# A change to a kernel

A Trainium2 kernel in Tile for eight cores. Each change is traced through the code before it is run; then its result is given, and at the end why.

## The inputs

From the reference program:

~~~python
D_MODEL = 1024
BATCH = 1
SEQ = 512
DEPTH = 1
D_MIX = D_MODEL
CONV_W = D_MIX // 4
LRU_W = (D_MIX - CONV_W) // 2
GLA_V = D_MIX - CONV_W - LRU_W
CONV_K = 31
LRU_CONV_K = 4
LRU_BLOCKS = 6
LRU_BW = LRU_W // LRU_BLOCKS
LRU_C = 8.0
GLA_HEADS = 4
GLA_DV = GLA_V // GLA_HEADS
GLA_DK = GLA_DV // 2
GLA_RANK = 16
GLA_TAU = 16.0
GLA_CHUNK = 64
IN_WIDTH = 2 * CONV_W + 2 * LRU_W + 2 * GLA_HEADS * GLA_DK + GLA_V + GLA_RANK + GLA_V
N_GROUPS = 4
EXPERTS_PER_GROUP = 4
TOP_K = 2
D_EXPERT = D_MODEL // 2
EPS = 1e-6
kernel_name = "hybrid_conv_rglru_gla_hmoe_adaln"
~~~

The reference program's inputs, by name, type and shape, before any split over the cores:

~~~text
x: bfloat16 [1, 512, 1024]
c: bfloat16 [1, 1024]
w_ada: bfloat16 [1, 1024, 6144]
b_ada: bfloat16 [1, 6144]
g_mix: bfloat16 [1, 1024]
w_in: bfloat16 [1, 1024, 2448]
conv_dw_w: bfloat16 [1, 31, 256]
conv_dw_b: bfloat16 [1, 256]
conv_ln_g: bfloat16 [1, 256]
conv_ln_b: bfloat16 [1, 256]
lru_conv_w: bfloat16 [1, 4, 384]
lru_conv_b: bfloat16 [1, 384]
lru_w_a: bfloat16 [1, 6, 64, 64]
lru_b_a: bfloat16 [1, 384]
lru_w_i: bfloat16 [1, 6, 64, 64]
lru_b_i: bfloat16 [1, 384]
lru_lam: bfloat16 [1, 384]
gla_w_gate: bfloat16 [1, 16, 192]
gla_b_gate: bfloat16 [1, 192]
gla_norm_g: bfloat16 [1, 384]
w_out: bfloat16 [1, 1024, 1024]
g_ffn: bfloat16 [1, 1024]
w_route_group: bfloat16 [1, 1024, 4]
b_route_group: bfloat16 [1, 4]
w_route_expert: bfloat16 [1, 4, 1024, 4]
b_route_expert: bfloat16 [1, 4, 4]
w_gate: bfloat16 [1, 4, 4, 1024, 512]
w_up: bfloat16 [1, 4, 4, 1024, 512]
w_down: bfloat16 [1, 4, 4, 512, 1024]
g_final: bfloat16 [1024]
~~~

## The kernel

This version passes the check below.

~~~python
from contextlib import ExitStack
import ml_dtypes
import numpy as np
from concourse import bass, mybir
from concourse.expressions import smin
BF = mybir.dt.bfloat16
F32 = mybir.dt.float32
F16 = mybir.dt.float16
ACT = mybir.ActivationFunctionType
ALU = mybir.AluOpType
AX = mybir.AxisListType
ET = mybir.EngineType
A8 = ("core_a", "core_b", "hbm")
RG = [list(range(8))]
EPS = 1e-6
NLE = "natural_log_exp_and_others"
EXO = "exp_and_others"
def input_shard_spec():
    exp = (None, ("core_a", "core_b"), "hbm", None, None)
    return {
        "w_ada": (None, A8, None),
        "c": (None, A8),
        "w_gate": exp,
        "w_up": exp,
        "w_down": exp,
    }
def _consts():
    p = np.arange(128)
    ident = (p[:, None] == p[None, :]).astype(np.float32)
    upper = (p[:, None] < p[None, :]).astype(np.float32)
    iota = np.broadcast_to(p[None, :], (128, 128)).astype(np.float32)
    tri = (p[:, None] <= p[None, :]).astype(np.float32)
    chm = ((p[:, None] % 32) == np.arange(32)[None, :]).astype(np.float32)
    sel = np.zeros((128, 4, 64), np.float32)
    for a in range(4):
        for q in range(128):
            sel[q, a, a * 16 + q % 16] = 1.0
    pair = (p[:, None] // 32 == p[None, :] // 32).astype(np.float32)
    rest = np.concatenate([upper, iota, tri, chm, sel.reshape(128, 256), pair], axis=1)
    return ident.astype(ml_dtypes.bfloat16), rest.astype(ml_dtypes.bfloat16)
def kernel(tc, ins, outs):
    nc = tc.nc
    V, S, G, T, SP = nc.vector, nc.scalar, nc.gpsimd, nc.tensor, nc.sync
    out = outs[0]
    c_id, c_rest = _consts()
    ident_d = nc.inline_tensor(c_id, name="kc_ident")
    rest_d = nc.inline_tensor(c_rest, name="kc_rest")
    def act(o, i, f, **kw):
        return S.activation(out=o, in_=i, func=f, **kw)
    def ts(eng, o, i, s1, s2, op0, op1=None, **kw):
        if op1 is None:
            return eng.tensor_scalar(out=o, in0=i, scalar1=s1, scalar2=None, op0=op0, **kw)
        return eng.tensor_scalar(out=o, in0=i, scalar1=s1, scalar2=s2, op0=op0, op1=op1, **kw)
    def stt(o, i, s, i1, op0, op1, **kw):
        return V.scalar_tensor_tensor(out=o, in0=i, scalar=s, in1=i1, op0=op0, op1=op1, **kw)
    def tt(eng, o, a, b, op):
        return eng.tensor_tensor(out=o, in0=a, in1=b, op=op)
    def exchange(o, i, stream=None, **kw):
        with tc.collective(replica_groups=RG, shared_outs=[o], sems=1, stream=stream) as cc:
            (sem,) = cc.sems
            inc = cc.remote_dma_broadcast_einops(o, i, remote_sem=sem, **kw)
            cc.wait_inc(sem, inc, acquire=[o])
    A2A = dict(rearrange="R (a p) S f -> S (R p) a f", sizes=dict(p=16))
    es = ExitStack()
    with es:
        sb = es.enter_context(tc.sbuf_pool(name="sb", bufs=1))
        es.enter_context(tc.manual_schedule(engines={ET.PE, ET.Activation, ET.DVE, ET.SP, ET.Pool}))
        def tl(shape, dt, name):
            return sb.tile(shape, dt, name=name)
        es0 = ExitStack()
        p0 = es0.enter_context(tc.sbuf_pool(name="ph0", bufs=1))
        def t0(shape, dt, name):
            return p0.tile(shape, dt, name=name)
        ps1 = ExitStack()
        pp = ps1.enter_context(tc.psum_pool(name="pp1", bufs=1, reuse_waits="tile"))
        def pt(shape, dt, tag, bufs=1):
            return pp.tile(shape, dt, name=tag, tag=tag, bufs=bufs)
        ccol = tl([128, 1], BF, "ccol")
        G.dma_start(out=ccol[:], in_=ins["c"][0].rearrange("(p o) -> p o", o=1))
        S.preload_act_table_set(NLE)
        wa = tl([128, 6144], BF, "wa")
        wad = ins["w_ada"][0]
        ident = tl([128, 128], BF, "ident")
        S.dma_start(out=ident[:], in_=ident_d[:])
        x_sb = t0([128, 4, 1024], BF, "x_sb")
        xd = ins["x"][0]
        for j in range(2):
            SP.dma_start(out=wa[:, 1024 * j:1024 * j + 1024], in_=wad[:, 1024 * j:1024 * j + 1024])
        for a in range(4):
            SP.dma_start(out=x_sb[:, a, :], in_=xd[a * 128:(a + 1) * 128, :])
        rows2 = tl([56, 128], BF, "rows2")
        S.dma_start(out=rows2[0:48, :], in_=ins["b_ada"][0].rearrange("(j p) -> j p", p=128))
        S.dma_start(out=rows2[48:56, :], in_=ins["g_mix"][0].rearrange("(j p) -> j p", p=128))
        warm = tl([128, 512], BF, "warm")
        V.memset(warm[:], 0.0)
        kb = tl([128, 4], F32, "kb")
        for j, val in enumerate((1024 * EPS, 1e-18, 96 * EPS, EPS)):
            V.memset(kb[:, j:j + 1], val)
        onesf = tl([128, 128], F32, "onesf")
        V.memset(onesf[:], 1.0)
        onesb = tl([128, 128], BF, "onesb")
        V.memset(onesb[:], 1.0)
        wi = tl([128, 8, 432], BF, "wi")
        V.memset(wi[:, :, 240:256], 0.0)
        V.memset(wi[:, :, 176:192], 0.0)
        rows1 = tl([42, 64], BF, "rows1")
        V.memset(rows1[:], 0.0)
        wgz = tl([64, 48], BF, "wgz")
        V.memset(wgz[:], 0.0)
        def rsq(o, i, col, n):
            act(o, i, ACT.Ln, bias=kb[0:n, col:col + 1])
            act(o, o, ACT.Exp, scale=-0.5)
        def warmup(tag, n, bufs=1):
            pw_ = pt([128, 512], F32, tag, bufs)
            for j in range(n):
                T.matmul(pw_[:], warm[:, 0:128], warm[:], start=True, stop=True)
        warmup("pA", 9)
        bulk = []
        def after(d, prev):
            tc.add_manual_dep(d.ins, prev.ins.name,
                              mybir.DependencyInfo(mybir.DependencyClass.Sync, mybir.DependencyReason.DATA),
                              reason="bulk loads leave room for exchanges")
        def load(o, i, behind=None):
            d = SP.dma_start(out=o, in_=i)
            if behind is not None:
                after(d, behind)
            elif len(bulk) >= 6:
                after(d, bulk[-6])
            bulk.append(d)
            return d
        gpid = G.partition_id()
        gblk = G.snap(smin(gpid, 5))
        ghead = G.snap(gpid // 2)
        G.dma_start(out=rows1[0:4, :], in_=ins["lru_conv_w"][0][:, bass.ds(gblk * 64, 64)])
        pid = SP.partition_id()
        blk = SP.snap(smin(pid, 5))
        head = SP.snap(pid // 2)
        wv = ins["w_in"][0].rearrange("(k p) c -> p k c", p=128)
        segs = [
            (0, 64, blk * 64 + 512), (64, 64, blk * 64 + 896),
            (256, 32, pid * 32), (288, 32, pid * 32 + 256), (320, 48, pid * 48 + 2064), (368, 16, None),
            (128, 48, head * 48 + 1280), (192, 48, head * 48 + 1472),
            (384, 48, pid * 48 + 1664),
        ]
        for o, w, src in segs:
            sl = slice(2048, 2064) if src is None else bass.ds(src, w)
            load(wi[:, :, o:o + w], wv[:, :, sl])
        lw = tl([64, 2, 64], BF, "lw")
        SP.dma_start(out=lw[:, 0, :], in_=ins["lru_w_a"][0][bass.ds(blk, 1), :, :].rearrange("b i j -> (b i) j"))
        SP.dma_start(out=lw[:, 1, :], in_=ins["lru_w_i"][0][bass.ds(blk, 1), :, :].rearrange("b i j -> (b i) j"))
        SP.dma_start(out=wgz[48:64, :], in_=ins["gla_w_gate"][0][:, bass.ds(head * 48, 48)])
        rows3 = tl([15, 128], BF, "rows3")
        SP.dma_start(out=rows3[12:15, :], in_=ins["gla_norm_g"][0].rearrange("(r a p) -> a r p", a=3, p=16))
        SP.dma_start(out=rows3[0:8, :], in_=ins["g_ffn"][0].rearrange("(j p) -> j p", p=128))
        SP.dma_start(out=rows3[8:10, :], in_=ins["conv_ln_g"][0].rearrange("(r a p) -> a r p", a=2, p=16))
        SP.dma_start(out=rows3[10:12, :], in_=ins["conv_ln_b"][0].rearrange("(r a p) -> a r p", a=2, p=16))
        rest = tl([128, 800], BF, "rest")
        SP.dma_start(out=rest[:], in_=rest_d[:])
        upper, iota, tri, chm = rest[:, 0:128], rest[:, 128:256], rest[:, 256:384], rest[:, 384:416]
        sel = rest[:, 416:672].rearrange("p (a m) -> p a m", a=4)
        pair = rest[:, 672:800]
        for j in range(2, 6):
            load(wa[:, 1024 * j:1024 * j + 1024], wad[:, 1024 * j:1024 * j + 1024])
        xo = tl([64, 1024], BF, "xo")
        load(xo[:], xd[bass.ds(pid * 64, 64), :])
        wr = tl([128, 8, 20], BF, "wr")
        load(wr[:, :, 0:4], ins["w_route_group"][0].rearrange("(k p) g -> p k g", p=128))
        for g in range(4):
            load(wr[:, :, 4 + 4 * g:8 + 4 * g],
                         ins["w_route_expert"][0, g].rearrange("(k p) e -> p k e", p=128))
        rb = tl([1, 20], BF, "rb")
        load(rb[:, 0:4], ins["b_route_group"][:, :])
        load(rb[:, 4:20], ins["b_route_expert"][:, :, :].rearrange("l g e -> l (g e)"))
        wo = tl([128, 9, 1024], BF, "wo")
        wod = ins["w_out"][0]
        for a in range(2):
            load(wo[:, a, :], wod[0:256, :].rearrange("(r a p) d -> a r p d", a=2, p=16)[a])
        for a in range(4):
            load(wo[0:96, 2 + a, :], wod[256:640, :].rearrange("(r a p) d -> a r p d", a=4, p=16)[a])
        for a in range(3):
            load(wo[:, 6 + a, :], wod[640:1024, :].rearrange("(r a p) d -> a r p d", a=3, p=16)[a])
        gfB = tl([64, 1024], BF, "gfB")
        load(gfB[:], ins["g_final"].rearrange("(o d) -> o d", o=1).to_broadcast([64, 1024]))
        wg = tl([128, 2, 8, 512], BF, "wg")
        wu = tl([128, 2, 8, 512], BF, "wu")
        wd = tl([128, 2, 4, 1024], BF, "wd")
        def load_up(e, behind=None):
            for w_, nm in ((wg, "w_gate"), (wu, "w_up")):
                for h in range(4):
                    load(w_[:, e, 2 * h:2 * h + 2, :],
                         ins[nm][0, 0, e].rearrange("(k p) f -> p k f", p=128)[:, 2 * h:2 * h + 2, :],
                         behind=bulk[-3] if behind is None and e else behind)
                    behind = None
        def load_down(e, behind=None):
            for h in range(4):
                load(wd[:, e, h:h + 1, :],
                     ins["w_down"][0, 0, e].rearrange("(k p) f -> p k f", p=128)[:, h:h + 1, :], behind=behind)
        load_up(0)
        load_down(0)
        cf = tl([128, 4], F32, "cf")
        cc2 = tl([128, 2], BF, "cc2")
        ts(V, cf[:, 0:1], ccol[:], -1.0, 80.0, ALU.mult, ALU.min)
        act(cf[:, 0:1], cf[:, 0:1], ACT.Exp)
        ts(V, cf[:, 1:2], cf[:, 0:1], 1.0, None, ALU.add)
        V.reciprocal(cf[:, 1:2], cf[:, 1:2])
        tt(V, cf[:, 2:3], cf[:, 1:2], ccol[:], ALU.mult)
        V.tensor_copy(cc2[:, 0:1], cf[:, 2:3])
        tt(V, cc2[:, 1:2], cf[:, 2:3], cc2[:, 0:1], ALU.subtract)
        identf = tl([128, 128], F32, "identf")
        part = tl([128, 48], F32, "part")
        pall1 = tl([128, 8, 16], F32, "pall1")
        pall2 = tl([128, 8, 32], F32, "pall2")
        modc = tl([128, 48], F32, "modc")
        pm = pt([128, 16, 2], F32, "pB")
        for j in range(16):
            T.matmul(pm[:, j, :], wa[:, j * 128:(j + 1) * 128], cc2[:], start=True, stop=True)
        warmup("pA", 3)
        V.tensor_reduce(out=part[:, 0:16], in_=pm[:], axis=AX.X, op=ALU.add)
        exchange(pall1[:], part[:, 0:16], stream="m1", repeat="R p f -> S p R f")
        cols2 = tl([128, 56], F32, "cols2")
        pc2 = pt([128, 56], BF, "pB")
        T.transpose(pc2[:], rows2[:], ident[0:56, 0:56])
        warmup("pA", 5)
        for j, nm in enumerate(["lru_conv_b", "lru_b_a", "lru_b_i", "lru_lam"]):
            G.dma_start(out=rows1[4 + j:5 + j, :], in_=ins[nm][:, bass.ds(gblk * 64, 64)])
        G.dma_start(out=rows1[8:9, 0:48], in_=ins["gla_b_gate"][:, bass.ds(ghead * 48, 48)])
        G.dma_start(out=rows1[9:10, 0:48], in_=ins["gla_norm_g"][:, bass.ds(gpid * 48, 48)])
        G.dma_start(out=rows1[10:41, 0:32], in_=ins["conv_dw_w"][0][:, bass.ds(gpid * 32, 32)])
        G.dma_start(out=rows1[41:42, 0:32], in_=ins["conv_dw_b"][:, bass.ds(gpid * 32, 32)])
        ss = tl([128, 4], F32, "ss")
        rinv = tl([128, 4], F32, "rinv")
        junk = t0([128, 1024], BF, "junk")
        junk2 = t0([128, 1024], BF, "junk2")
        dg = t0([128, 2, 4, 128], BF, "dg")
        def sqsum(eng, a):
            if eng is V:
                stt(junk2[:], x_sb[:, a, :], 1.0, x_sb[:, a, :], ALU.mult, ALU.mult, accum_out=ss[:, a:a + 1])
            else:
                act(junk[:], x_sb[:, a, :], ACT.Square, accum_out=ss[:, a:a + 1])
        def diags(b):
            for a in range(b, b + 2):
                stt(dg[:, 1, a, :], ident[:], rinv[:, a:a + 1], dg[:, 0, a, :], ALU.mult, ALU.subtract)
        sqsum(S, 0)
        sqsum(V, 1)
        sqsum(S, 2)
        V.tensor_copy(cols2[:], pc2[:])
        g32 = tl([128, 8], F32, "g32")
        ts(V, g32[:], cols2[:, 48:56], 32.0, None, ALU.mult)
        sqsum(V, 3)
        rsq(rinv[:, 0:2], ss[:, 0:2], 0, 128)
        for a in range(2):
            act(dg[:, 0, a, :], ident[:], ACT.Copy, scale=rinv[:, a:a + 1])
        rsq(rinv[:, 2:4], ss[:, 2:4], 0, 128)
        for a in range(2, 4):
            act(dg[:, 0, a, :], ident[:], ACT.Copy, scale=rinv[:, a:a + 1])
        diags(0)
        s1 = tl([128, 8], F32, "s1")
        V.tensor_reduce(out=modc[:, 0:16], in_=pall1[:].rearrange("p r f -> p f r"), axis=AX.X, op=ALU.add)
        tt(V, modc[:, 0:16], modc[:, 0:16], cols2[:, 0:16], ALU.add)
        stt(s1[:], modc[:, 8:16], 1.0, g32[:], ALU.add, ALU.mult)
        diags(2)
        def xn_part(px, k, a):
            for j in range(2):
                T.matmul(px[:, a * 128:(a + 1) * 128], x_sb[:, a, k * 128:(k + 1) * 128], dg[:, j, a, :],
                         start=j == 0, stop=j == 1)
        xns = [pt([128, 512], F32, "xn", 4) for k in range(4)]
        xns += [pt([128, 512], F32, "pC"), pt([128, 512], F32, "pV")]
        for k0, k1 in ((0, 4), (4, 6)):
            for b in range(2):
                for k in range(k0, k1):
                    for a in range(2 * b, 2 * b + 2):
                        xn_part(xns[k], k, a)
        def xnorm(k):
            px = pt([128, 512], F32, "xn", 4)
            for a in range(4):
                xn_part(px, k, a)
            return px
        cols1 = tl([64, 42], F32, "cols1")
        pairf = tl([128, 128], F32, "pairf")
        upf = tl([128, 128], F32, "upf")
        hf = [t0([128, 512], F32, f"hf{i}") for i in range(4)]
        hh = tl([128, 8, 512], BF, "hh")
        hl = tl([128, 8, 512], BF, "hl")
        lruw = tl([64, 2, 64], F32, "lruw")
        wgf = tl([64, 48], F32, "wgf")
        hb = tl([128, 1], F32, "hb")
        sp4 = tl([64, 8], F32, "sp4")
        wcol = tl([128, 8], F32, "wcol")
        wdg = tl([128, 8, 32], F16, "wdg")
        def params():
            ts(V, hb[0:64, :], cols1[:, 5:6], 0.5, None, ALU.mult)
            ts(V, hb[64:128, :], cols1[:, 6:7], 0.5, None, ALU.mult)
            act(sp4[:, 0:1], cols1[:, 7:8], ACT.Abs)
            act(sp4[:, 1:2], sp4[:, 0:1], ACT.Exp, scale=-1.0)
            act(sp4[:, 2:3], sp4[:, 1:2], ACT.Ln, bias=1.0)
            ts(V, sp4[:, 3:4], cols1[:, 7:8], -1.0, 0.0, ALU.mult, ALU.max)
        def params2():
            tt(V, sp4[:, 3:4], sp4[:, 3:4], sp4[:, 2:3], ALU.add)
            ts(V, sp4[:, 7:8], cols1[:, 8:9], -1.0, None, ALU.mult)
            ts(V, sp4[:, 4:5], sp4[:, 3:4], 4.0, None, ALU.mult)
            ts(V, sp4[:, 5:6], sp4[:, 3:4], -4.0, None, ALU.mult)
            ts(V, sp4[:, 6:7], sp4[:, 3:4], -8.0, None, ALU.mult)
        def proj(dst, c0, k):
            for j, hx in enumerate((hh, hl)):
                T.matmul(dst[:], wi[:, k, c0:c0 + 128], hx[:, k, :], start=k == 0 and j == 0, stop=k == 7 and j == 1)
        LAG = 3
        for k in range(8):
            t = hf[k % 4]
            act(t[:], xns[k][:], ACT.Identity, scale=s1[:, k:k + 1], bias=modc[:, k:k + 1])
            (G if k % 4 else V).tensor_copy(hh[:, k, :], t[:])
            tt(V, hl[:, k, :], t[:], hh[:, k, :], ALU.subtract)
            if k + 6 < 8:
                xns.append(xnorm(k + 6))
            if k == 0:
                pA = pt([128, 512], F32, "pA")
            if k == 4:
                pC = pt([128, 512], F32, "pC")
                pV = pt([128, 4, 48], F32, "pV")
            proj(pA, 0, k)
            if k == 4:
                pc1 = pt([64, 42], BF, "pB")
                T.transpose(pc1[:], rows1[:], ident[0:42, 0:42])
            if k >= 4:
                proj(pC, 256, k - 4)
        act(cols1[:], pc1[:], ACT.Copy)
        G.tensor_copy(identf[:], ident[:])
        pB = pt([128, 512], F32, "pB")
        params()
        S.preload_act_table_set(EXO)
        G.tensor_copy(lruw[:], lw[:])
        G.tensor_copy(wgf[:], wgz[:])
        es0.close()
        es1 = ExitStack()
        p1 = es1.enter_context(tc.sbuf_pool(name="ph1", bufs=1, reuse_waits="tile"))
        def t1(shape, dt, name):
            return p1.tile(shape, dt, name=name)
        u4 = t1([128, 544], F16, "u4")
        G.memset(u4[:], 0.0)
        xb = t1([64, 512], F32, "xb")
        xb2 = t1([128, 512], F32, "xb2")
        ysq = t1([64, 512], F32, "ysq")
        qg = t1([64, 512], F32, "qg")
        ga = t1([48, 512], F32, "ga")
        gst = t1([48, 512], F32, "gst")
        def conv4(j):
            d = 3 - j
            stt(xb[:, d:512], pA[0:64, 0:512 - d], cols1[:, j:j + 1], xb[:, d:512], ALU.mult, ALU.add)
        def projv(a):
            for k in range(8):
                for j, hx in enumerate((hh, hl)):
                    T.matmul(pV[:, a, :], hx[:, k, a * 128:(a + 1) * 128], wi[:, k, 384:432],
                             start=k == 0 and j == 0, stop=k == 7 and j == 1)
        for k in range(4, 8):
            proj(pC, 256, k)
        for k in range(2):
            proj(pB, 128, k)
        act(xb[:], pA[0:64, :], ACT.Identity, scale=cols1[:, 3:4], bias=cols1[:, 4:5])
        for j in range(3):
            conv4(j)
        params2()
        act(qg[:], pC[64:128, :], ACT.Copy)
        tC = t1([112, 512], F32, "tC")
        act(tC[:], pC[0:112, :], ACT.Tanh, scale=0.5)
        act(ysq[:], pA[64:128, :], ACT.Square, scale=(0.7978845608028654 * 0.044715) ** 0.5)
        stt(ysq[:], ysq[:], 0.7978845608028654, pA[64:128, :], ALU.add, ALU.mult)
        G.tensor_copy(xb2[64:128, :], xb[:])
        G.memset(wcol[96:128, 7:8], 0.0)
        for i in range(4):
            n = 8 if i < 3 else 7
            ts(G, wcol[32 * i:32 * i + 32, 0:n],
               cols1[0:32, 10 + i:10 + i + 4 * (n - 1) + 1:4], 0.5, None, ALU.mult)
        for g in range(8):
            ts(G, wdg[:, g, :], chm, wcol[:, g:g + 1], None, ALU.mult)
        yth = ysq
        act(yth[:], ysq[:], ACT.Tanh)
        pR = pt([128, 512], F32, "xn", 4)
        T.matmul(pR[:], lruw[:].rearrange("p g c -> p (g c)"), xb[:], start=True, stop=True)
        pG = pt([48, 512], F32, "xn", 4)
        T.matmul(pG[:], wgf[:], qg[:], start=True, stop=True)
        stt(u4[0:32, 30:542], tC[32:64, :], 1.0, pC[0:32, :], ALU.add, ALU.mult)
        for i in range(1, 4):
            V.tensor_copy(u4[32 * i:32 * i + 32, 30 - i:542 - i], u4[0:32, 30:542])
        thr = t1([128, 512], F32, "thr")
        act(thr[:], pR[:], ACT.Tanh, scale=0.5, bias=hb[:])
        tv = t1([64, 512], F32, "tv")
        act(tv[:], thr[0:64, :], ACT.Tanh, scale=sp4[:, 4:5], bias=sp4[:, 4:5])
        av = t1([64, 512], F32, "av")
        act(av[:], thr[0:64, :], ACT.Exp, scale=sp4[:, 5:6], bias=sp4[:, 5:6])
        S.preload_act_table_set(NLE)
        ts(V, gst[:], pG[:], cols1[0:48, 8:9], 0.0, ALU.add, ALU.min)
        stt(ga[:], gst[:], 2.0, pG[:], ALU.mult, ALU.subtract)
        act(ga[:], ga[:], ACT.Exp, bias=sp4[0:48, 7:8])
        act(ga[:], ga[:], ACT.Ln, bias=1.0)
        for k in range(2, 4):
            proj(pB, 128, k)
        pcv = pt([32, 512], F32, "xn", 4)
        for g in range(8):
            T.matmul(pcv[:], wdg[:, g, :], u4[:, 4 * g:4 * g + 512], start=g == 0, stop=g == 7)
        for k in range(4, 8):
            proj(pB, 128, k)
        m1 = t1([64, 512], F32, "m1")
        tt(V, m1[:], av[:], av[:], ALU.mult)
        stt(m1[:], m1[:], 1.0, tv[:], ALU.add, ALU.mult)
        yv = ysq
        stt(yv[:], yth[:], 1.0, pA[64:128, :], ALU.add, ALU.mult)
        ixb = t1([64, 512], F32, "ixb")
        stt(ixb[:], thr[64:128, :], 1.0, xb2[64:128, :], ALU.add, ALU.mult)
        act(m1[:], m1[:], ACT.Ln, bias=kb[0:64, 1:2])
        act(m1[:], m1[:], ACT.Exp, scale=0.5)
        msgC = t1([32, 512], F32, "msgC")
        act(msgC[:], pcv[:], ACT.Identity, bias=cols1[0:32, 41:42])
        rcs = t1([128, 2, 2, 64], F32, "rcs")
        rc = rcs[:, 0]
        exchange(rc, msgC[:].rearrange("q (s t) -> q s t", s=8), stream="c", **A2A)
        gB = gst
        V.tensor_tensor_scan(out=gB[:], data0=gst[:], data1=ga[:], initial=0.0, op0=ALU.add, op1=ALU.subtract)
        mid = gB[:, 63:448:128]
        gd = t1([48, 4, 128], F32, "gd")
        tt(V, gd[:], gB[:].rearrange("p (n c) -> p n c", c=128), mid.unsqueeze(2).to_broadcast([48, 4, 128]), ALU.subtract)
        gf = t1([48, 3], F32, "gf")
        tt(V, gf[:], gB[:, 191:448:128], gB[:, 63:320:128], ALU.subtract)
        gd2 = gd[:].rearrange("p n c -> p (n c)")
        gc = ga
        act(gc[:], gd2, ACT.Exp, scale=1.0 / 16.0)
        gr = t1([48, 512], F32, "gr")
        act(gr[:], gd2, ACT.Exp, scale=-1.0 / 16.0)
        act(gf[:], gf[:], ACT.Exp, scale=1.0 / 16.0)
        tt(V, m1[:], m1[:], ixb[:], ALU.mult)
        qin = ga
        stt(qin[:], pB[0:48, :], 48.0 ** -0.5, gc[:], ALU.mult, ALU.mult)
        kin = gr
        tt(V, kin[:], pB[64:112, :], gr[:], ALU.mult)
        for a in range(4):
            projv(a)
        pwm = pt([128, 512], F32, "xn", 4)
        def keep_warm(n):
            for j in range(n):
                T.matmul(pwm[:], warm[:, 0:128], warm[:], start=True, stop=True)
        keep_warm(4)
        psc = pt([128, 4, 128], F32, "xn", 4)
        pkt = pt([128, 4, 48], F32, "xn", 4)
        for n in range(4):
            sl = slice(128 * n, 128 * n + 128)
            T.matmul(psc[:, n, :], kin[:, sl], qin[:, sl], start=True, stop=True)
        for n in range(3):
            T.transpose(pkt[:, n, :], kin[:, 128 * n:128 * n + 128], identf[0:48, 0:48])
        hv = m1
        V.tensor_tensor_scan(out=hv[:], data0=av[:], data1=m1[:], initial=0.0, op0=ALU.mult, op1=ALU.add)
        vt = t1([128, 4, 48], F32, "vt")
        act(vt[:], pV[:], ACT.Copy)
        sc = t1([128, 4, 128], F32, "sc")
        tt(V, sc[:], psc[:], tri.unsqueeze(1).to_broadcast([128, 4, 128]), ALU.mult)
        pm2 = pt([128, 32, 2], F32, "xn", 4)
        def modulate(j0, j1):
            for j in range(j0, j1):
                T.matmul(pm2[:, j, :], wa[:, (16 + j) * 128:(17 + j) * 128], cc2[:], start=True, stop=True)
        act(rcs[:, 1], rc, ACT.Square)
        kt = t1([128, 3, 48], F32, "kt")
        act(kt[:], pkt[:, 0:3, :], ACT.Copy)
        keep_warm(2)
        pkv = pt([48, 3, 48], F32, "pB")
        for n in range(3):
            T.matmul(pkv[:, n, :], kt[:, n, :], vt[:, n, :], start=True, stop=True)
        pln = pt([128, 2, 64], F32, "xn", 4)
        for a in range(2):
            T.matmul(pln[:], onesf[:], rcs[:, :, a, :], start=a == 0, stop=a == 1)
        kvg = t1([48, 3, 48], F32, "kvg")
        tt(V, kvg[:], pkv[:], gf[:].unsqueeze(2).to_broadcast([48, 3, 48]), ALU.mult)
        for n in range(1, 3):
            stt(kvg[:, n, :], kvg[:, n - 1, :], gf[:, n:n + 1], kvg[:, n, :], ALU.mult, ALU.add)
        msgL = t1([64, 512], F32, "msgL")
        stt(msgL[:], hv[:], 0.25, yv[:], ALU.mult, ALU.mult)
        rL = t1([128, 4, 64], F32, "rL")
        mu = t1([128, 64], F32, "mu")
        ts(V, mu[:], pln[:, 0, :], 1.0 / 256, None, ALU.mult)
        var = t1([128, 64], F32, "var")
        tt(V, var[:], mu[:], mu[:], ALU.mult)
        stt(var[:], pln[:, 1, :], 1.0 / 256, var[:], ALU.mult, ALU.subtract)
        tt(V, rc, rc, mu[:].unsqueeze(1).to_broadcast([128, 2, 64]), ALU.subtract)
        exchange(rL[:], msgL[:].rearrange("q (s t) -> q s t", s=8), stream="l", **A2A)
        ogv = t1([48, 512], F32, "ogv")
        stt(ogv[:], tC[64:112, :], 1.0, pC[64:112, :], ALU.add, ALU.mult)
        rO = t1([128, 3, 64], F32, "rO")
        exchange(rO[:], ogv[:].rearrange("q (s t) -> q s t", s=8), stream="o", **A2A)
        po = pt([48, 512], F32, "xn", 4)
        for n in range(4):
            T.matmul(po[:, 128 * n:128 * n + 128], vt[:, n, :], sc[:, n, :], start=n == 0, stop=False)
        for n in range(1, 4):
            sl = slice(128 * n, 128 * n + 128)
            T.matmul(po[:, sl], kvg[:, n - 1, :], qin[:, sl], start=False, stop=n == 3)
        def split(n, nm):
            hi = tl([128, n, 64], F16, nm + "h")
            lo = tl([128, n, 64], F16, nm + "l")
            return hi, lo
        mxC, mxL, mxG = split(2, "mxC"), split(4, "mxL"), split(3, "mxG")
        def split_into(m, src):
            act(m[0][:], src, ACT.Copy)
            tt(V, m[1][:], src, m[0][:], ALU.subtract)
        msgG = t1([48, 512], F32, "msgG")
        act(msgG[:], po[:], ACT.Copy)
        rG = t1([128, 3, 64], F32, "rG")
        exchange(rG[:], msgG[:].rearrange("q (s t) -> q s t", s=8), stream="g", **A2A)
        act(mxL[0][:], rL[:], ACT.Copy)
        rsq(var[:], var[:], 3, 128)
        tt(V, mxL[1][:], rL[:], mxL[0][:], ALU.subtract)
        G.tensor_copy(pairf[:], pair)
        G.tensor_copy(upf[:], upper)
        ones16 = tl([128, 128], F16, "ones16")
        G.memset(ones16[:], 1.0)
        wrf = tl([128, 8, 20], F32, "wrf")
        G.tensor_copy(wrf[:], wr[:])
        rbf = tl([1, 20], F32, "rbf")
        G.tensor_copy(rbf[:], rb[:])
        pc3 = pt([128, 15], BF, "pV")
        T.transpose(pc3[:], rows3[:], ident[0:15, 0:15])
        cols3 = tl([128, 15], F32, "cols3")
        act(cols3[:, 0:12], pc3[:, 0:12], ACT.Copy)
        act(cols3[:, 12:15], pc3[:, 12:15], ACT.Copy, scale=0.5 * 96.0 ** 0.5)
        pxo = pt([128, 8, 64], BF, "pC")
        for k in range(8):
            T.transpose(pxo[:, k, :], xo[:, k * 128:(k + 1) * 128], ident[0:64, 0:64])
        xoT = t1([128, 8, 64], BF, "xoT")
        act(xoT[:], pxo[:], ACT.Copy)
        modulate(0, 32)
        V.tensor_reduce(out=part[:, 16:48], in_=pm2[:], axis=AX.X, op=ALU.add)
        exchange(pall2[:], part[:, 16:48], stream="m2", repeat="R p f -> S p R f")
        tt(V, rc, rc, var[:].unsqueeze(1).to_broadcast([128, 2, 64]), ALU.mult)
        for a in range(2):
            ts(V, rc[:, a, :], rc[:, a, :], cols3[:, 8 + a:9 + a], cols3[:, 10 + a:11 + a], ALU.mult, ALU.add)
        lth = t1([128, 2, 64], F32, "lth")
        ts(V, lth[:], rc, -1.0, 40.0, ALU.mult, ALU.min)
        pX = [pt([128, 4, 64], F32, "pA"), pt([128, 4, 64], F32, "pV")]
        x1T = tl([128, 8, 64], F32, "x1T")
        x1b = t1([128, 8, 64], BF, "x1b")
        def oproj(chunks, first, last, js=range(8)):
            for j in js:
                for i, (m, a, w, n) in enumerate(chunks):
                    T.matmul(pX[j // 4][:, j % 4, :], wo[0:n, w, j * 128:(j + 1) * 128], m[0:n, a, :],
                             start=first and i == 0 and j % 4 == 0, stop=last and i == len(chunks) - 1 and j % 4 == 3)
        def parts(m, n, w0, rows=128):
            return [(m[v], a, w0 + a, rows) for v in range(2) for a in range(n)]
        oproj(parts(mxL, 4, 2, 96), True, False, range(4))
        gsq = t1([128, 3, 64], F32, "gsq")
        d_gsq = act(gsq[:], rG[:], ACT.Square)
        load_up(1, d_gsq)
        gs1 = t1([128, 64], F32, "gs1")
        V.tensor_reduce(out=gs1[:], in_=gsq[:].rearrange("p a t -> p t a"), axis=AX.X, op=ALU.add)
        act(lth[:], lth[:], ACT.Exp)
        act(lth[:], lth[:], ACT.Ln, bias=1.0)
        act(lth[:], lth[:], ACT.Exp, scale=-1.0)
        for a in range(3):
            stt(rG[:, a, :], rG[:, a, :], cols3[:, 12 + a:13 + a], rO[:, a, :], ALU.mult, ALU.mult)
        pgs = pt([128, 64], F32, "xn", 4)
        T.matmul(pgs[:], pairf[:], gs1[:], start=True, stop=True)
        oproj(parts(mxL, 4, 2, 96), True, False, range(4, 8))
        gri = t1([128, 64], F32, "gri")
        rsq(gri[:], pgs[:], 2, 128)
        tt(V, rG[:], rG[:], gri[:].unsqueeze(1).to_broadcast([128, 3, 64]), ALU.mult)
        split_into(mxG, rG[:])
        tt(V, lth[:], lth[:], rc, ALU.mult)
        split_into(mxC, lth[:])
        oproj(parts(mxG, 3, 6), False, False)
        V.tensor_reduce(out=modc[:, 16:48], in_=pall2[:].rearrange("p r f -> p f r"), axis=AX.X, op=ALU.add)
        tt(V, modc[:, 16:48], modc[:, 16:48], cols2[:, 16:48], ALU.add)
        gt1, sh2, sc2, gt2 = modc[:, 16:24], modc[:, 24:32], modc[:, 32:40], modc[:, 40:48]
        s2 = tl([128, 8], F32, "s2")
        stt(s2[:], sc2, 1.0, cols3[:, 0:8], ALU.add, ALU.mult)
        ts(V, s2[:], s2[:], 32.0, None, ALU.mult)
        gdg = tl([128, 8, 128], F16, "gdg")
        tt(G, gdg[:], ident[:].unsqueeze(1).to_broadcast([128, 8, 128]),
           gt2.unsqueeze(2).to_broadcast([128, 8, 128]), ALU.mult)
        wrs = tl([128, 8, 20], F32, "wrs")
        tt(V, wrs[:], wrf[:], s2[:].unsqueeze(2).to_broadcast([128, 8, 20]), ALU.mult)
        lbt = t1([128, 8, 20], F32, "lbt")
        tt(V, lbt[:], wrf[:], sh2.unsqueeze(2).to_broadcast([128, 8, 20]), ALU.mult)
        lbs = t1([128, 20], F32, "lbs")
        V.tensor_reduce(out=lbs[:], in_=lbt[:].rearrange("p k e -> p e k"), axis=AX.X, op=ALU.add)
        oproj(parts(mxC, 2, 0), False, True)
        plb = pt([64, 20], F32, "pC")
        T.matmul(plb[:], onesf[:, 0:64], lbs[:], start=True, stop=False)
        T.matmul(plb[:], onesf[0:1, 0:64], rbf[:], start=False, stop=True)
        lbB = tl([64, 20], F32, "lbB")
        act(lbB[:], plb[:], ACT.Copy)
        for j in range(8):
            stt(x1T[:, j, :], pX[j // 4][:, j % 4, :], gt1[:, j:j + 1], xoT[:, j, :], ALU.mult, ALU.add)
        sqx = t1([128, 8, 64], BF, "sqx")
        pxb = [pt([64, 512], BF, "xn", 4) for h in range(2)]
        pss = pt([64, 1], F32, "xn", 4)
        xnb = [tl([64, 512], BF, f"xnb{h}") for h in range(2)]
        xall = [tl([128, 4, 512], BF, f"xall{h}") for h in range(2)]
        def share(h):
            exchange(xall[h][:], xnb[h][:], stream=f"x{h}", repeat="R (a p) f -> S (R p) a f", sizes=dict(p=16))
        plg = pt([64, 20], F32, "xn", 4)
        for h in range(2):
            sl = slice(4 * h, 4 * h + 4)
            act(sqx[:, sl, :], x1T[:, sl, :], ACT.Square)
            for k in range(4 * h, 4 * h + 4):
                T.matmul(plg[:], x1T[:, k, :], wrs[:, k, :], start=k == 0, stop=k == 7)
        for k in range(8):
            T.matmul(pss[:], sqx[:, k, :], onesb[:, 0:1], start=k == 0, stop=k == 7)
        for h in range(2):
            sl = slice(4 * h, 4 * h + 4)
            act(x1b[:, sl, :], x1T[:, sl, :], ACT.Copy)
            for k in range(4):
                T.transpose(pxb[h][:, k * 128:(k + 1) * 128], x1b[:, 4 * h + k, :], ident[:])
        comb = tl([64, 8, 2], F32, "comb")
        ri2_ = tl([64, 1], F32, "ri2")
        ri2 = ri2_[:]
        rsq(ri2, pss[:], 0, 64)
        act(xnb[0][:], pxb[0][:], ACT.Copy, scale=ri2)
        share(0)
        act(xnb[1][:], pxb[1][:], ACT.Copy, scale=ri2)
        lg = tl([64, 20], F32, "lg")
        stt(lg[:], plg[:], ri2, lbB[:], ALU.mult, ALU.add)
        r = tl([64, 64], F32, "r")
        gmx, gs_, tot, ws_ = r[:, 0:1], r[:, 1:2], r[:, 2:3], r[:, 3:4]
        gd_, neg, top, lm, dl, we = r[:, 4:8], r[:, 8:12], r[:, 12:20], r[:, 20:36], r[:, 36:52], lg[:, 4:20]
        V.tensor_reduce(out=gmx, in_=lg[:, 0:4], axis=AX.X, op=ALU.max)
        ts(V, neg, lg[:, 0:4], gmx, -1e30, ALU.is_lt, ALU.mult)
        tt(V, lm.rearrange("p (g e) -> p g e", g=4), lg[:, 4:20].rearrange("p (g e) -> p g e", g=4),
           neg.unsqueeze(2).to_broadcast([64, 4, 4]), ALU.add)
        V.max(out=top, in_=lm)
        ts(V, dl, lm, top[:, 0:1], -80.0, ALU.subtract, ALU.max)
        ts(V, gd_, lg[:, 0:4], gmx, None, ALU.subtract)
        act(dl, dl, ACT.Exp)
        act(gd_, gd_, ACT.Exp, accum_out=gs_)
        V.reciprocal(gs_, gs_)
        stt(we, lm, top[:, 1:2], dl, ALU.is_ge, ALU.mult, accum_out=ws_)
        V.reciprocal(tot, ws_)
        ts(V, comb[:].rearrange("p s e -> p (s e)"), we, tot, gs_, ALU.mult, ALU.mult)
        ps1.close()
        es1.close()
        ps2 = ExitStack()
        pp = ps2.enter_context(tc.psum_pool(name="pp2", bufs=1, reuse_waits="tile"))
        p2 = es.enter_context(tc.sbuf_pool(name="ph2", bufs=1, reuse_waits="tile"))
        def t2(shape, dt, name):
            return p2.tile(shape, dt, name=name)
        cw = tl([128, 4, 2], F32, "cw")
        exchange(cw[:], comb[:].rearrange("p s e -> p (s e)"), stream="w", rearrange="R (a p) (S e) -> S (R p) a e", sizes=dict(p=16))
        share(1)
        S.preload_act_table_set("silu_and_others")
        pf = [pt([64, 512], F32, f"pf{h}") for h in range(2)]
        for k in range(8):
            T.matmul(pf[k // 4][:, (k % 4) * 128:(k % 4) * 128 + 128], x1T[:, k, :], identf[:],
                     start=k % 4 == 0, stop=False)
        g2B = tl([128, 1024], F32, "g2B")
        for h in range(2):
            pgb = pt([128, 512], F32, "ph", 3)
            T.matmul(pgb[:], ones16[:], gdg[:, 4 * h:4 * h + 4, :].rearrange("p k c -> p (k c)"), start=True, stop=True)
            act(g2B[:, h * 512:(h + 1) * 512], pgb[:], ACT.Copy)
        warmup("ph", 3, 3)
        mkb = tl([128, 4, 2], BF, "mkb")
        ts(V, mkb[:], cw[:], 0.0, None, ALU.is_gt)
        mkn = tl([128, 4, 2], BF, "mkn")
        ts(V, mkn[:], cw[:], 0.0, 1024.0, ALU.is_le, ALU.mult)
        ppos = pt([128, 4, 2], F32, "ps", 1)
        T.matmul(ppos[:], upper, mkb[:], start=True, stop=False)
        for a in range(3):
            T.matmul(ppos[:, a + 1:4, :], onesb[:], mkb[:, a:a + 1, :].to_broadcast([128, 3 - a, 2]), start=False, stop=False)
        T.matmul(ppos[:], ident[:], mkn[:], start=False, stop=True)
        warmup("ph", 4, 3)
        pos = tl([128, 4, 2], F32, "pos")
        V.tensor_copy(pos[:], ppos[:])
        cwb = tl([128, 4, 2], BF, "cwb")
        G.tensor_copy(cwb[:], cw[:])
        P = t2([128, 4, 2, 128], BF, "P")
        for a in range(4):
            for e in range(2):
                d = ts(V, P[:, a, e, :], iota, pos[:, a, e:e + 1], None, ALU.is_equal)
        load_down(1, d)
        hs = t2([128, 8, 256], BF, "hs")
        for k in range(8):
            ph = pt([128, 256], F32, "ph", 3)
            for a in range(4):
                T.matmul(ph[:], xall[k // 4][:, a, (k % 4) * 128:(k % 4) * 128 + 128], P[:, a, :, :].rearrange("p e s -> p (e s)"),
                         start=a == 0, stop=a == 3)
            if k % 2:
                act(hs[:, k, :], ph[:], ACT.Identity, scale=s2[:, k:k + 1], bias=sh2[:, k:k + 1])
            else:
                ts(V, hs[:, k, :], ph[:], s2[:, k:k + 1], sh2[:, k:k + 1], ALU.mult, ALU.add)
        ys = t2([128, 2, 1024], BF, "ys")
        PT = t2([128, 2, 4, 128], BF, "PT")
        def down(e):
            for h in range(2):
                sl = slice(h * 512, (h + 1) * 512)
                py = pt([128, 512], F32, "ph", 3)
                for m in range(4):
                    T.matmul(py[:], hid[e][:, m, :], wd[:, e, m, sl], start=m == 0, stop=m == 3)
                stt(ys[:, e, sl], py[:], ws[:, e:e + 1], g2B[:, sl], ALU.mult, ALU.mult)
        hid = []
        for e in range(2):
            pg = pt([128, 4, 128], F32, "pg")
            pu = [pt([128, 2, 128], F32, "pu"), pt([128, 2, 128], F32, "ph", 3)]
            hd = t2([128, 4, 128], BF, f"hid{e}")
            sg = t2([128, 4, 128], F32, f"sg{e}")
            for w_, dst in ((wg, pg), (wu, None)):
                for m in range(4):
                    for k in range(8):
                        T.matmul(dst[:, m, :] if dst else pu[m // 2][:, m % 2, :], w_[:, e, k, m * 128:(m + 1) * 128], hs[:, k, e * 128:(e + 1) * 128],
                                 start=k == 0, stop=k == 7)
                    if w_ is wu and m % 2:
                        tt(V, hd[:, m - 1:m + 1, :], sg[:, m - 1:m + 1, :], pu[m // 2][:], ALU.mult)
                if w_ is wg:
                    act(sg[:], pg[:], ACT.Silu)
                    if e:
                        down(0)
            hid.append(hd)
            if not e:
                pw = pt([128, 2], F32, "ph", 3)
                for i in range(2):
                    for a in range(4):
                        T.matmul(pw[:, i:i + 1], P[:, a, i, :], cwb[:, a, i:i + 1], start=a == 0, stop=a == 3)
                ws = tl([128, 2], F32, "ws")
                V.tensor_copy(ws[:], pw[:])
            ppt = pt([128, 4, 128], BF, "ps", 1)
            for a in range(4):
                T.transpose(ppt[:, a, :], P[:, a, e, :], ident[:])
            act(PT[:, e, :, :], ppt[:], ACT.Copy)
        down(1)
        S.preload_act_table_set(NLE)
        gfF = t2([64, 1024], F32, "gfF")
        G.tensor_scalar(out=gfF[:], in0=gfB[:], scalar1=32.0, scalar2=None, op0=ALU.mult)
        ss3 = tl([64, 4], F32, "ss3")
        junk3 = t2([64, 512], BF, "junk3")
        rvs = []
        for h in range(2):
            sl = slice(h * 512, h * 512 + 512)
            ysb = t2([128, 4, 512], BF, f"ysb{h}")
            for a in range(4):
                psy = pt([128, 512], F32, ("pg", "pu", "ph", "ph")[a], (1, 1, 3, 3)[a])
                for e in range(2):
                    T.matmul(psy[:], PT[:, e, a, :], ys[:, e, sl], start=e == 0, stop=e == 1)
                if a % 2:
                    act(ysb[:, a, :], psy[:], ACT.Copy)
                else:
                    V.tensor_copy(ysb[:, a, :], psy[:])
            rv = t2([128, 4, 512], BF, f"rv{h}")
            exchange(rv[:], ysb[:], stream=f"y{h}", rearrange="R (S p) a f -> S (R p) a f", sizes=dict(p=16))
            rvs.append(rv)
        xg = [t2([64, 512], F32, f"xg{h}") for h in range(2)]
        for h in range(2):
            for a in range(4):
                T.matmul(pf[h][:], sel[:, a, :], rvs[h][:, a, :], start=False, stop=a == 3)
            act(junk3[:], pf[h][:], ACT.Square, accum_out=ss3[:, h:h + 1])
            if h:
                tt(V, ss3[:, 2:3], ss3[:, 0:1], ss3[:, 1:2], ALU.add)
                rsq(ss3[:, 3:4], ss3[:, 2:3], 0, 64)
            tt(V, xg[h][:], pf[h][:], gfF[:, h * 512:h * 512 + 512], ALU.mult)
        for h in range(2):
            sl = slice(h * 512, h * 512 + 512)
            res = t2([64, 512], BF, f"res{h}")
            if h:
                ts(V, res[:], xg[h][:], ss3[:, 3:4], None, ALU.mult)
            else:
                act(res[:], xg[h][:], ACT.Copy, scale=ss3[:, 3:4])
            fo = t2([64, 8, 512], BF, f"fo{h}")
            exchange(fo[:], res[:], stream=f"f{h}", repeat="R p f -> S p R f")
            SP.dma_start(out=out[0][:, sl].rearrange("(r p) f -> p r f", p=64), in_=fo[:])
        ps2.close()
~~~

## The check

Each version is built for the chip and then run in the instruction-level simulator with its race detector on. The run must end, and the outputs must be finite and agree with the reference within bounds. A version can fail by a data race, a semaphore race, a deadlock, NaN or inf, wrong values, a read of memory that it has not written, or a refusal by the build. The simulator fills memory that was never written with NaN and refuses most reads of bytes that still belong to an earlier tile. Tile gives a tile its slot at its first write; tiles of one tag take their slots in the order in which the code first writes them, while other ready work may be reordered; a deadlock over slots is found when the kernel is built.

## Change 1, to the kernel above

~~~diff
--- before.py
+++ after.py
@@ -660,7 +660,9 @@
         T.matmul(ppos[:], ident[:], mkn[:], start=False, stop=True)
         warmup("ph", 4, 3)
         pos = tl([128, 4, 2], F32, "pos")
-        V.tensor_copy(pos[:], ppos[:])
+        ts(V, pos[:], ppos[:], 100.0, None, ALU.add)
+        pcnt = pt([1, 4, 2], F32, "ps", 1)
+        T.matmul(pcnt[:], onesb[:, 0:1], mkb[:], start=True, stop=True)
         cwb = tl([128, 4, 2], BF, "cwb")
         G.tensor_copy(cwb[:], cw[:])
         P = t2([128, 4, 2, 128], BF, "P")
@@ -668,6 +670,10 @@
             for e in range(2):
                 d = ts(V, P[:, a, e, :], iota, pos[:, a, e:e + 1], None, ALU.is_equal)
         load_down(1, d)
+        cnt = tl([1, 2], F32, "cnt")
+        V.tensor_reduce(out=cnt[:], in_=pcnt[:].rearrange("p a e -> p e a"), axis=AX.X, op=ALU.add)
+        most = tl([1, 1], mybir.dt.int32, "most")
+        V.tensor_reduce(out=most[:], in_=cnt[:], axis=AX.X, op=ALU.max)
         hs = t2([128, 8, 256], BF, "hs")
         for k in range(8):
             ph = pt([128, 256], F32, "ph", 3)
@@ -678,6 +684,8 @@
                 act(hs[:, k, :], ph[:], ACT.Identity, scale=s2[:, k:k + 1], bias=sh2[:, k:k + 1])
             else:
                 ts(V, hs[:, k, :], ph[:], s2[:, k:k + 1], sh2[:, k:k + 1], ALU.mult, ALU.add)
+        full = nc.values_load(most[0:1, 0:1], engines=(ET.PE, ET.Activation, ET.DVE), min_val=0, max_val=512,
+                              skip_runtime_bounds_check_because="a count of at most 512 tokens")
         ys = t2([128, 2, 1024], BF, "ys")
         PT = t2([128, 2, 4, 128], BF, "PT")
         def down(e):
@@ -687,7 +695,7 @@
                 for m in range(4):
                     T.matmul(py[:], hid[e][:, m, :], wd[:, e, m, sl], start=m == 0, stop=m == 3)
                 stt(ys[:, e, sl], py[:], ws[:, e:e + 1], g2B[:, sl], ALU.mult, ALU.mult)
-        hid = []
+        hid, sgs = [], []
         for e in range(2):
             pg = pt([128, 4, 128], F32, "pg")
             pu = [pt([128, 2, 128], F32, "pu"), pt([128, 2, 128], F32, "ph", 3)]
@@ -705,6 +713,7 @@
                     if e:
                         down(0)
             hid.append(hd)
+            sgs.append(sg)
             if not e:
                 pw = pt([128, 2], F32, "ph", 3)
                 for i in range(2):
@@ -718,6 +727,62 @@
             act(PT[:, e, :, :], ppt[:], ACT.Copy)
         down(1)
         S.preload_act_table_set(NLE)
+        ysx = [v.rearrange("p (e k) c -> p e (k c)", e=2) for v in (hh[:, 0:4, :], hh[:, 4:8, :], hl[:, 0:4, :])]
+        PTx = [v.rearrange("p k (b c) -> p k b c", b=4) for v in (hl[:, 4:6, :], hl[:, 6:8, :])]
+        PTx.append(wa[:, 0:1024].rearrange("p (e b c) -> p e b c", e=2, b=4))
+        posx = tl([128, 4, 2], F32, "posx")
+        sgx, hdx = sgs[0], hid[0]
+        def more(p):
+            ts(V, posx[:], pos[:], -128.0 * (p + 1), None, ALU.add)
+            for a in range(4):
+                for e in range(2):
+                    ts(V, P[:, a, e, :], iota, posx[:, a, e:e + 1], None, ALU.is_equal)
+            for k in range(8):
+                ph = pt([128, 256], F32, "ph", 3)
+                for a in range(4):
+                    T.matmul(ph[:], xall[k // 4][:, a, (k % 4) * 128:(k % 4) * 128 + 128],
+                             P[:, a, :, :].rearrange("p e s -> p (e s)"), start=a == 0, stop=a == 3)
+                ts(V, hs[:, k, :], ph[:], s2[:, k:k + 1], sh2[:, k:k + 1], ALU.mult, ALU.add)
+            pw = pt([128, 2], F32, "ph", 3)
+            for e in range(2):
+                for a in range(4):
+                    T.matmul(pw[:, e:e + 1], P[:, a, e, :], cwb[:, a, e:e + 1], start=a == 0, stop=a == 3)
+            V.tensor_copy(ws[:], pw[:])
+            for e in range(2):
+                ppt = pt([128, 4, 128], BF, "ps", 1)
+                for a in range(4):
+                    T.transpose(ppt[:, a, :], P[:, a, e, :], ident[:])
+                V.tensor_copy(PTx[p][:, e, :, :], ppt[:])
+                pg, pu = pt([128, 4, 128], F32, "pg"), pt([128, 4, 128], F32, "pu")
+                for w_, dst in ((wg, pg), (wu, pu)):
+                    for m in range(4):
+                        for k in range(8):
+                            T.matmul(dst[:, m, :], w_[:, e, k, m * 128:(m + 1) * 128], hs[:, k, e * 128:(e + 1) * 128],
+                                     start=k == 0, stop=k == 7)
+                ts(V, sgx[:], pg[:], -1.0, 40.0, ALU.mult, ALU.min)
+                act(sgx[:], sgx[:], ACT.Exp)
+                act(sgx[:], sgx[:], ACT.Ln, bias=1.0)
+                act(sgx[:], sgx[:], ACT.Exp, scale=-1.0)
+                tt(V, sgx[:], sgx[:], pg[:], ALU.mult)
+                tt(V, hdx[:], sgx[:], pu[:], ALU.mult)
+                for h in range(2):
+                    sl = slice(h * 512, (h + 1) * 512)
+                    py = pt([128, 512], F32, "ph", 3)
+                    for m in range(4):
+                        T.matmul(py[:], hdx[:, m, :], wd[:, e, m, sl], start=m == 0, stop=m == 3)
+                    stt(ysx[p][:, e, sl], py[:], ws[:, e:e + 1], g2B[:, sl], ALU.mult, ALU.mult)
+        def overflow(h, ysb):
+            with tc.If(full > 28):
+                if h == 0:
+                    for p in range(3):
+                        more(p)
+                sl = slice(h * 512, h * 512 + 512)
+                for a in range(4):
+                    psy = pt([128, 512], F32, "ph", 3)
+                    for p in range(3):
+                        for e in range(2):
+                            T.matmul(psy[:], PTx[p][:, e, a, :], ysx[p][:, e, sl], start=p == 0 and e == 0, stop=p == 2 and e == 1)
+                    tt(V, ysb[:, a, :], ysb[:, a, :], psy[:], ALU.add)
         gfF = t2([64, 1024], F32, "gfF")
         G.tensor_scalar(out=gfF[:], in0=gfB[:], scalar1=32.0, scalar2=None, op0=ALU.mult)
         ss3 = tl([64, 4], F32, "ss3")
@@ -734,6 +799,7 @@
                     act(ysb[:, a, :], psy[:], ACT.Copy)
                 else:
                     V.tensor_copy(ysb[:, a, :], psy[:])
+            overflow(h, ysb)
             rv = t2([128, 4, 512], BF, f"rv{h}")
             exchange(rv[:], ysb[:], stream=f"y{h}", rearrange="R (S p) a f -> S (R p) a f", sizes=dict(p=16))
             rvs.append(rv)
~~~

### Trace

1. Hunks in order.
   - Hunk 1: `pos` becomes `ppos + 100`. A new PSUM tile `pcnt` [1,4,2] takes tag "ps" (1 slot) and gets one matmul from `onesb` and `mkb`.
   - Hunk 2: new SBUF tiles `cnt` [1,2] F32 and `most` [1,1] int32, each written by a VectorE reduce.
   - Hunk 3: `values_load` of `most` for PE, Activation and DVE, giving `full`.
   - Hunks 4 and 5: `sgs` keeps both `sg` tiles.
   - Hunk 6: views of `hh`, `hl` and `wa` as `ysx` and `PTx`, a tile `posx`, `more(p)`, and `overflow(h, ysb)` under `tc.If(full > 28)`. Tags "ph", "ps", "pg" and "pu" are used again.
   - Hunk 7: `overflow(h, ysb)` is called before each `y{h}` exchange.

2. Does adding 100 lose tokens? `upper` (p < q) makes `ppos` the number of earlier chosen tokens, so ranks run 0, 1, 2, and so on. An unchosen token gets 1024 more.
   - Rank 0 has `pos` 100, and rank 27 has 127. The first pass, which compares with `iota` 0..127, holds ranks 0..27, which is 28 tokens.
   - `more(0)` subtracts 128: rank 28 goes to 0 and rank 155 to 127. `more(1)` covers ranks 156..283, and `more(2)` covers 284..411.
   - Unchosen tokens have at least 1124 before any shift and at least 740 after -384, so they never match.
   - Ranks of 412 and above would be lost. The earlier kernel had only 128 slots per expert and passed, and the mean load is 512·2/16 = 64, so such ranks are not in play.
   - The condition `full > 28` matches the 28 places exactly. With a count of 28, the largest rank is 27 and the block is rightly skipped.

3. Slots of tag "ps". `ppos` is read last by `ts(V, pos[:], ppos[:], 100.0, ...)`. `pcnt` is first written after that line, so PE waits for DVE there, and DVE needs only the earlier `ppos` matmuls. The reduce into `cnt` reads `pcnt`, and only later does `ppt` take the slot. PE reaches `ppt` long after DVE's reduce, which depends on a matmul PE has already issued. No cycle arises.

4. Are the operands of the count legal? `onesb[:, 0:1]` is [128,1], and `mkb` is [128,4,2], so the output is 1 partition by 8 columns in its own bank, with `start=True`. Each DVE reduce has one input: `pcnt` from PSUM for `cnt`, and `cnt` from SBUF for `most`. `most` converts an fp32 maximum of at most 512 to int32, exact below 2^24. It is a 4-byte max, not a narrow sum. The Trainium skill's VectorE page gives fp32 compute internally, with integers exact in that range. Whether the builder objects to an int32 output of `tensor_reduce` is not printed.

5. Who writes `most` before the load? DVE writes `cnt`, then `most`, both before the `hs` loop. `values_load` stands after that loop. PE waits for DVE at that load, and DVE at that point needs from PE only matmuls that PE issued earlier. The three named engines are exactly those used inside the block: `more` and `overflow` hold T, V and `act` lines only, with no G or SP line. So no engine branches without a value.

6. Shapes of the views.
   - `hh[:, 0:4, :]` is [128,4,512], and as `p e (k c)` with e=2 it gives [128,2,1024], the shape of `ys`. `hh[:, 4:8]` and `hl[:, 0:4]` do the same for p=1 and p=2.
   - `hl[:, 4:6]` and `hl[:, 6:8]` become [128,2,4,128].
   - `wa[:, 0:1024]` becomes [128,2,4,128].
   - All are BF, and the five `hh`/`hl` regions are disjoint.

7. Are those bytes still wanted, or already given away? `hh`, `hl` and `wa` come from `tl`, the pool that lasts the whole kernel, not from `ph0` or `ph1`, which are closed. The last readers are `proj` and `projv` for `hh`/`hl`, and the `pm` matmuls for `wa` columns 0..1023 (`modulate` starts at column 2048). These PE reads feed values already consumed before `pp2` opens. Tile tracks the write-after-read in any case. `sgs[0]` and `hid[0]` were last read for the first pass by `hd`'s products and `down(0)`, both earlier in the code.

8. One trip of `more(0)`.
   - `P` is overwritten. Its first-pass readers are the `hs` matmuls, `pw` and the `PT` transposes, all earlier, and `PT` holds its own copy.
   - `hs` and `ws` are overwritten after `down(1)` read them. No line after the block reads `P`, `hs` or `ws`.
   - `pw` completes column 0 before column 1 starts. `pg` and `pu` finish each m before the next `start`, so clearing the bank's bits harms no open sum. `pf0` and `pf1`, whose sums are open, sit in other banks.
   - Each of `tt(sgx, pg)`, `tt(hdx, pu)` and `stt(py, g2B)` has one PSUM input.
   - p=1 and p=2 run the same lines; empty slots give `ws` = 0, hence zero rows in `ysx`.

9. Is the replaced Silu right? -x is capped at 40, then Exp, Ln with bias 1 and Exp with scale -1 give 1/(1+e^-x), times `pg`. At a cap of 40 the largest Exp is about 2.4e17, finite. Both functions are in the NLE set preloaded after `down(1)`, and the Trainium skill's ScalarE page lists that set as holding exp and ln together.

10. PSUM count in `pp2`: pf0, pf1, "ph" ×3, "ps", "pg" and "pu" make 8 banks. `pu` grows from 1 KiB to 2 KiB, still one bank. Could "ph" run dry? Inside the block each `ph`, `pw`, `py` and `psy` is read by a DVE line right after its matmuls, and PE and DVE keep the same order, so the three slots turn over.

11. `overflow(0)`: `psy` sums six matmuls, `start` only at p=0, e=0. `tt(V, ysb, ysb, psy)` adds to `ysb`, whose odd a came from ACT; Tile orders that. The exchange reads `ysb` after the block. `overflow(1)` reads `ysx` and `PTx` under the same `full`, so they are written whenever they are read. The bf16 add rounds a token's sum once more, a small error.

12. New SBUF bytes are three small tiles, so no space question arises. How the builder balances semaphores over a skipped `If` next to the `y0` and `y1` exchanges is not printed.

13. Nothing found makes a certain fault. The riskiest access is the reuse of `hh`, `hl` and `wa` inside the conditional block. It is closed by their `tl` allocation and by the last reads in `projv` and the `pm` matmuls. What remains is the unseen handling of the `If` and of the int32 reduce. The forecast is a pass, with the extra passes really executed.

Verdict before the run: it passes the check (chance of passing: 73 in 100).

### Result

The version passed the check.

## Why change 1 passed

A near version was refused by the build:

~~~text
ValueError: Not enough space for pool "ph2" with 82.03125 kb per partition, max_allocated=0 in MemoryType.SB. There was 70.125 kb per partition left
Pool allocated at kernel.py:721
~~~

From that version to this one:

~~~diff
--- before.py
+++ after.py
@@ -696,5 +696,5 @@
                     T.matmul(py[:], hid[e][:, m, :], wd[:, e, m, sl], start=m == 0, stop=m == 3)
                 stt(ys[:, e, sl], py[:], ws[:, e:e + 1], g2B[:, sl], ALU.mult, ALU.mult)
-        hid = []
+        hid, sgs = [], []
         for e in range(2):
             pg = pt([128, 4, 128], F32, "pg")
@@ -714,4 +714,5 @@
                         down(0)
             hid.append(hd)
+            sgs.append(sg)
             if not e:
                 pw = pt([128, 2], F32, "ph", 3)
@@ -727,9 +728,9 @@
         down(1)
         S.preload_act_table_set(NLE)
-        ysx = [t2([128, 2, 1024], BF, f"ysx{p}") for p in range(3)]
-        PTx = [t2([128, 2, 4, 128], BF, f"PTx{p}") for p in range(3)]
-        posx = t2([128, 4, 2], F32, "posx")
-        sgx = t2([128, 4, 128], F32, "sgx")
-        hdx = t2([128, 4, 128], BF, "hdx")
+        ysx = [v.rearrange("p (e k) c -> p e (k c)", e=2) for v in (hh[:, 0:4, :], hh[:, 4:8, :], hl[:, 0:4, :])]
+        PTx = [v.rearrange("p k (b c) -> p k b c", b=4) for v in (hl[:, 4:6, :], hl[:, 6:8, :])]
+        PTx.append(wa[:, 0:1024].rearrange("p (e b c) -> p e b c", e=2, b=4))
+        posx = tl([128, 4, 2], F32, "posx")
+        sgx, hdx = sgs[0], hid[0]
         def more(p):
             ts(V, posx[:], pos[:], -128.0 * (p + 1), None, ALU.add)
~~~

The reader should look first at where the extra passes keep their results. Three passes need `ysx` (3 × 4096 B), `PTx` (3 × 2048 B), `sgx` (2048 B), `hdx` (1024 B) and `posx` (32 B): 21,536 B, or 21.03125 KiB per partition.

The near version took all of them from `t2`. The other `ph2` tiles, from `P` to both `fo`, add up to 62,464 B, or 61 KiB. The sum is the 82.03125 KiB of the message, against 70.125 left. The rule, from the message, is that the pool must fit in what the live pools leave.

This version views `hh`, `hl` and `wa[:, 0:1024]` instead, takes `sgx, hdx = sgs[0], hid[0]`, and moves only `posx` to `tl`. `ph2` is back to 61 KiB.

The reuse is sound. These three tiles come from `tl`, so their bytes belong to no later tile. Their last readers, `proj`, `projv` and the `pm` matmuls, stand earlier, and Tile orders the overwrite. `sgs[0]` and `hid[0]` were last read by the first pass's product and `down(0)`. The five `hh`/`hl` regions do not overlap, and every view has the shape of the tile it replaces.

The 28 places of the first pass match `full > 28`, and three more passes reach rank 411.

On a chip. No chip run of this version is shown, and a pass in the simulator leaves that open.

The trace in hindsight. The forecast was right. Steps 6 and 7 decided it: the views have the right shapes and lie on persistent tiles with no readers left. Step 12 agrees, with only `cnt`, `most` and `posx` as new bytes.

Step 10 is false in "`pu` grows from 1 KiB to 2 KiB": the tail's `psy`, [128,512] F32, already used tag "pu" at a = 1, so its slot was 2 KiB before the change. Step 8 is false in saying that `down(1)` read `hs`: `down` reads `hid`, `wd`, `ws` and `g2B`, and the last first-pass readers of `hs` are the gate and up matmuls of e = 1. They stand before `down(1)`, so the overwrite is still safe.

The pass settles for build and simulator the two open doubts, the int32 output of `tensor_reduce` and the `If` beside the `y0` and `y1` exchanges; both had rested on unseen builder behaviour. The 1024 choices over 16 experts average 64, so at least one core must have taken the branch. A count above 412 is not run as far as the print shows.

To carry over. When an added conditional path needs scratch, add its tiles to the pool in bytes. If it borrows old tiles instead, check that their pool is still open, that every earlier reader is done, and that the views match in shape and do not overlap.
